# A change to a kernel

A Trainium2 kernel in raw Bass. Each change is traced through the code before it is run; then its result is given, and at the end why.

## The inputs

From the reference program:

~~~python
D_MODEL = 1024
BATCH = 1
SEQ = 512
DEPTH = 1
N_DIFF_HEADS = 4
DIFF_QK_DIM = 64
DIFF_V_DIM = 2 * DIFF_QK_DIM
DIFF_WIDTH = N_DIFF_HEADS * DIFF_V_DIM
N_RET_HEADS = 4
RET_QK_DIM = 64
RET_V_DIM = 2 * RET_QK_DIM
RET_WIDTH = N_RET_HEADS * RET_V_DIM
MIX_WIDTH = DIFF_WIDTH + RET_WIDTH
PROJ_SIZES = (
    N_DIFF_HEADS * 2 * DIFF_QK_DIM,
    N_DIFF_HEADS * 2 * DIFF_QK_DIM,
    DIFF_WIDTH,
    N_RET_HEADS * RET_QK_DIM,
    N_RET_HEADS * RET_QK_DIM,
    RET_WIDTH,
    RET_WIDTH,
)
PROJ_WIDTH = sum(PROJ_SIZES)
PROJ_SPLITS = tuple(int(s) for s in np.cumsum(PROJ_SIZES)[:-1])
ROPE_THETA = 10000.0
Q_BLOCK = 128
RET_CHUNK = 128
RMS_EPS = 1e-5
N_EXPERTS = 32
TOP_K = 4
D_FF_EXPERT = D_MODEL
SWIGLU_LIMIT = 7.0
SWIGLU_ALPHA = 1.702
MOE_BLOCK = 128
kernel_name = 'hybrid_diffattn_retention_moe'
_drawn_inputs = setup_inputs
def setup_inputs(seed: int = 0) -> dict:
    key = jax.random.key(seed)
    ks = jax.random.split(key, 20)
    f32 = jnp.float32
    L = DEPTH
    x = jax.random.normal(ks[0], (BATCH, SEQ, D_MODEL), f32)
    positions = jnp.broadcast_to(jnp.arange(SEQ, dtype=jnp.int32), (BATCH, SEQ))
    norm1_g = 1.0 + 0.02 * jax.random.normal(ks[1], (L, D_MODEL), f32)
    w_in = jax.random.normal(ks[2], (L, D_MODEL, PROJ_WIDTH), f32) * D_MODEL ** -0.5
    lambda_q1 = 0.1 * jax.random.normal(ks[3], (L, DIFF_QK_DIM), f32)
    lambda_k1 = 0.1 * jax.random.normal(ks[4], (L, DIFF_QK_DIM), f32)
    lambda_q2 = 0.1 * jax.random.normal(ks[5], (L, DIFF_QK_DIM), f32)
    lambda_k2 = 0.1 * jax.random.normal(ks[6], (L, DIFF_QK_DIM), f32)
    diff_norm_g = 1.0 + 0.02 * jax.random.normal(ks[7], (L, DIFF_V_DIM), f32)
    ret_norm_g = 1.0 + 0.02 * jax.random.normal(ks[8], (L, N_RET_HEADS, RET_V_DIM), f32)
    w_o = jax.random.normal(ks[9], (L, MIX_WIDTH, D_MODEL), f32) * MIX_WIDTH ** -0.5
    norm2_g = 1.0 + 0.02 * jax.random.normal(ks[10], (L, D_MODEL), f32)
    w_router = jax.random.normal(ks[11], (L, D_MODEL, N_EXPERTS), f32) * D_MODEL ** -0.5
    b_router = 0.01 * jax.random.normal(ks[12], (L, N_EXPERTS), f32)
    w_moe_in = jax.random.normal(ks[13], (L, N_EXPERTS, D_MODEL, 2 * D_FF_EXPERT), f32) * D_MODEL ** -0.5
    b_moe_in = 0.01 * jax.random.normal(ks[14], (L, N_EXPERTS, 2 * D_FF_EXPERT), f32)
    w_moe_out = jax.random.normal(ks[15], (L, N_EXPERTS, D_FF_EXPERT, D_MODEL), f32) * D_FF_EXPERT ** -0.5
    b_moe_out = 0.01 * jax.random.normal(ks[16], (L, N_EXPERTS, D_MODEL), f32)
    norm_f_g = 1.0 + 0.02 * jax.random.normal(ks[17], (D_MODEL,), f32)
    return {'x': x, 'positions': positions, 'norm1_g': norm1_g, 'w_in': w_in,
            'lambda_q1': lambda_q1, 'lambda_k1': lambda_k1,
            'lambda_q2': lambda_q2, 'lambda_k2': lambda_k2,
            'diff_norm_g': diff_norm_g, 'ret_norm_g': ret_norm_g, 'w_o': w_o,
            'norm2_g': norm2_g, 'w_router': w_router, 'b_router': b_router,
            'w_moe_in': w_moe_in, 'b_moe_in': b_moe_in,
            'w_moe_out': w_moe_out, 'b_moe_out': b_moe_out, 'norm_f_g': norm_f_g}
def setup_inputs(seed=0):
    import zlib
    import numpy as np
    out = dict(_drawn_inputs(seed))
    spreads = {}
    factors = {'lambda_q2': 8.0, 'b_moe_in': 8.0, 'b_moe_out': 8.0, 'norm_f_g': 2.881}
    for name, (base, spread) in spreads.items():
        noise = np.random.default_rng([zlib.crc32(name.encode()), seed]).standard_normal(out[name].shape)
        drawn = base * np.exp(spread * noise) if base else spread * noise
        out[name] = __import__('jax').numpy.asarray(drawn.astype(out[name].dtype))
    for name, factor in factors.items():
        out[name] = (out[name] * factor).astype(out[name].dtype)
    return out
~~~

## The kernel

This version passes the check below. Parts that the changes do not touch are left out, as marked.

~~~python
from contextlib import ExitStack
import math
import numpy as np
import concourse.bass as bass
from concourse import mybir
F32 = mybir.dt.float32
F32R = mybir.dt.float32r
BF16 = mybir.dt.bfloat16
I32 = mybir.dt.int32
U32 = mybir.dt.uint32
ALU = mybir.AluOpType
ACT = mybir.ActivationFunctionType
# ... lines 13 to 16 left out
NT = SEQ // P
KT = D // P
# ... lines 19 to 31 left out
TOPK = 4
FF = 1024
# ... lines 34 to 42 left out
QUARTERS = KT // 2
# ... lines 44 to 47 left out
SLOTS = P
MAX_PASSES = SEQ * TOPK // SLOTS + NE - 1
# ... lines 50 to 54 left out
NOWHERE = 2 * TOPK * SEQ
# ... lines 56 to 91 left out
def build(nc, x, positions, norm1_g, w_in, lambda_q1, lambda_k1, lambda_q2, lambda_k2, diff_norm_g,
# ... lines 93 to 95 left out
    with ctx:
        def sb(name, shape, dt=F32):
            return ctx.enter_context(nc.sbuf_tensor(name, shape, dt))
        def sem(name):
            return ctx.enter_context(nc.semaphore(name))
# ... lines 101 to 124 left out
        with nc.sbuf_tensor("operands", [P, 20480], F32R) as operands:
            pass
        work = sb("work", [P, 21504])
# ... lines 128 to 194 left out
        by_choice = w(4352, TOPK * NE).rearrange("p (e r) -> p e r", r=TOPK)
# ... lines 196 to 198 left out
        entry_space = w(11776, NT * TOPK * 4 + LIST_WORDS)
        entries = entry_space[:, 0:NT * TOPK * 4].bitcast(I32).rearrange("p (j r c) -> p j r c", j=NT, r=TOPK)
        def entry_row(i, r):
            a = ((NT - 1 - i) * TOPK + r) * 4
            return entry_space[:, a:a + LIST_WORDS].bitcast(I32)
        entry_at = w(19008, NT * TOPK).bitcast(I32).rearrange("p (i r) -> p i r", i=NT)
        of_rank = w(19024, TOPK * NE).rearrange("p (r e) -> p r e", r=TOPK)
        chosen = w(19152, 2 * TOPK * NE).rearrange("p (a r e) -> p a r e", a=2, r=TOPK)
        chosen_sum = w(19408, 2 * TOPK).rearrange("p (a r) -> p a r", a=2)
        nth = w(19416, TOPK)
# ... lines 209 to 238 left out
        b_in_parts = operands[:, 17920:17920 + FF]
        gf_row = w(12288, D)
        x_rows = w(13312, D)
        pick_bias = operands[:, 6144:6144 + 2 * SLOTS].rearrange("p (f t) -> p f t", f=2)
# ... lines 243 to 251 left out
        def tail_pair(i):
            return pair[(0, 1, 3, 2)[i]]
# ... lines 254 to 259 left out
        pair = [ctx.enter_context(nc.psum_tensor(f"pair{i}", [P, 2, 512], F32)) for i in range(4)]
        bank = [pair[i // 2][:, i % 2, :] for i in range(8)]
# ... lines 262 to 336 left out
        h2_ready = sem("h2_ready")
# ... lines 338 to 342 left out
        h2_stored = sem("h2_stored")
# ... lines 344 to 356 left out
        b_in_split = sem("b_in_split")
# ... lines 358 to 364 left out
        bias_out_ready = sem("bias_out_ready")
# ... lines 366 to 374 left out
        xT_lo_made = sem("xT_lo_made")
        pick_ready = sem("pick_ready")
# ... lines 377 to 383 left out
        experts_listed = sem("experts_listed")
# ... lines 385 to 430 left out
        def up_chunk(e, half, k):
            rows = of_expert(w_moe_in, e).rearrange("e (a k p) c -> a (e p) k c", p=P, a=QUARTERS)[k]
            return rows[:, :, half * HALF:(half + 1) * HALF]
        def down_chunk(e, k):
            return of_expert(w_moe_out, e).rearrange("e (a k p) c -> a (e p) k c", p=P, a=QUARTERS)[k]
# ... lines 436 to 460 left out
        def _(sp):
# ... lines 462 to 495 left out
            def one_pass(p):
                e, before = expert_of(p), expert_of(p - 1)
                for k in range(QUARTERS):
                    load(p, k, up_chunk(e, 0, k))
                for k in range(QUARTERS):
                    load(p, DOWN + k, down_chunk(before, k))
                for k in range(QUARTERS):
                    load(p, SECOND + k, up_chunk(e, 1, k))
            def first_load(n):
                sp.dma_start(raw[n], up_chunk(0, n // QUARTERS, n % QUARTERS)).then_inc(raw_full[n], 16)
# ... lines 506 to 519 left out
            for k in range(RAW - QUARTERS, QUARTERS):
# ... lines 521 to 527 left out
            for k in range(QUARTERS):
# ... lines 529 to 540 left out
        def _(pe):
# ... lines 542 to 590 left out
            def scores(u):
# ... lines 592 to 594 left out
                for m in range(2):
                    rows = slice(64 * m, 64 * m + 64)
                    n = (i + 1) * P
                    dst = pair[u % 2][:, m, 0:n]
                    pe.matmul(dst, qkT[rows, h, i * P:(i + 1) * P], qkT[rows, K_AT + h, 0:n],
                              start=True, stop=False, skip_group_check=True)
                for m in range(2):
                    mm = pe.matmul(pair[u % 2][:, m, i * P:(i + 1) * P], ident_bf[:, :], causal_bf[:, :],
# ... lines 603 to 664 left out
            def ret_kvs():
                pe.wait_ge(k_scaled, NT)
                for j in range(NT - 1):
                    for h in range(NH):
                        rows = slice(64 * (h % 2), 64 * (h % 2) + 64)
                        at_j = (j % 2) * 256 + (h // 2) * P
                        mm = pe.matmul(pair[0][rows, j // 2, at_j:at_j + P], proj[:, j, CRK + h * DQ:CRK + (h + 1) * DQ],
                                       proj[:, j, CRV + h * P:CRV + (h + 1) * P], start=True, stop=True)
                mm.then_inc(ret_kv, 1)
            def ret_score(i):
                if i == 3:
                    pe.wait_ge(ret_decayed, 1)
                for h in range(NH):
                    rows = slice(64 * (h % 2), 64 * (h % 2) + 64)
                    mm = pe.matmul(pair[ret_scores_at[i]][:, h % 2, (h // 2) * P:(h // 2 + 1) * P],
# ... lines 680 to 682 left out
            def ret_output(i):
# ... lines 684 to 689 left out
                for q in range(NH // 2):
                    dst = [pair[ret_out_at[i]][:, r, q * P:(q + 1) * P] for r in range(2)]
# ... lines 692 to 709 left out
            def mix_turn(i):
# ... lines 711 to 716 left out
                if i == NT - 1:
                    pe.wait_ge(bias_out_ready, 2)
# ... lines 719 to 730 left out
            def mix_high(i):
                dst = pair[1 + i % 2]
# ... lines 733 to 749 left out
            def mix_low(i):
                dst = pair[1 + i % 2]
# ... lines 752 to 805 left out
                mm.then_inc(place_ready, 1)
            def gate_transpose(i):
                pe.wait_ge(gate_parts_ready, 2 * (i + 1))
                pe.transpose(bank[4][0:3 * NE, (i - 2) * P:(i - 1) * P], gate_parts[:, i].rearrange("p a e -> p (a e)"),
                             ident).then_inc(gates_transposed, 1)
            def bias_product(i):
                pe.wait_ge(gateT_ready, i + 1)
                if i == 0:
                    pe.wait_ge(b_out_split, 1)
                pe.wait_ge(mixT_by_act, 2 * (i + 3))
                pe.wait_ge(mixT_by_dve, 2 * (i + 3))
                for f in range(2):
                    pe.matmul(pair[0][:, f, :], gateT[:, i * P:(i + 1) * P],
                              b_out_parts[:, f * 512:(f + 1) * 512], start=True, stop=True).then_inc(bias_out_product, 1)
            mix_turn(0)
            mix_high(0)
            mix_low(0)
            mix_turn(1)
            mix_high(1)
            router(0)
            mix_low(1)
            for i in range(2, NT):
                mix_turn(i)
                places(i - 2)
                mix_high(i)
                bias_product(i - 2)
                router(i - 1)
                mix_low(i)
            places(2)
            def first_rows(j):
                pe.wait_ge(first_slots_made, j + 1)
                pe.wait_ge(h2_ready, j + 1)
                if j == 0:
                    pe.wait_ge(x2_ready, 2 * NT)
                for k in range(KT):
                    if j == 0 and k == 3:
                        router_turned(NT - 1)
                    mm = pe.matmul(bank[4 + k // KH][:, k % KH * P:(k % KH + 1) * P], h2_row[:, j, k * P:(k + 1) * P],
                                   first_slots[:, j, :], start=(j == 0 and k % KH == 0), stop=(j == NT - 1),
                                   skip_group_check=True)
                    if j == NT - 1 and k % KH == KH - 1:
                        mm.then_inc(x_transposed, 1)
            router(3)
            first_rows(0)
            first_rows(2)
            places(3)
            for j in range(NT):
                mm = pe.matmul(bank[3][:, 64:64 + NE], ones_bf[:, :], picked_bf[:, j, :],
# ... lines 854 to 859 stand in the diff
                    pe.wait_ge(gathered, 16 * p)
                for k in range(KH):
                    mm = pe.transpose(bank[6 + a][:, k * P:(k + 1) * P],
                                      x_rows[:, (a * KH + k) * P:(a * KH + k + 1) * P], ident)
                mm.then_inc(x_transposed, 1)
            def product(p, j, dst, k0, left_hi, left_lo, start, stop):
                c = Step(p, j)
                pe.wait_ge(hi_made, c.number + 1)
                for k in range(2):
                    for f in range(2):
                        cols = slice(f * 512, (f + 1) * 512)
                        pe.matmul(dst[:, f, :], left_hi[:, k0 + k, :], hi[c.buffer][:, k, cols],
                                  start=(start and k == 0), stop=False)
                        pe.matmul(dst[:, f, :], left_lo[:, k0 + k, :], hi[c.buffer][:, k, cols],
                                  start=False, stop=False)
                pe.wait_ge(lo_made, c.number + 1)
                for k in range(2):
                    for f in range(2):
                        cols = slice(f * 512, (f + 1) * 512)
# ... lines 879 to 888 stand in the diff
                product(p, j, pair[2], 2 * k, actT_hi, actT_lo, k == 0, k == QUARTERS - 1)
            def act_transposes(p, g):
                pe.wait_ge(act_ready, p * 2 + (g + 1))
                for n in range(4):
                    mm = pe.transpose(bank[7][:, n * P:(n + 1) * P], act_rows[:, g, n * P:(n + 1) * P], ident)
                mm.then_inc(act_transposed, 1)
            def first_half(p):
                pe.wait_ge(pick_ready, p + 1)
                pe.wait_ge(half_read, p * 2 - 1)
                bias_of_half(0)
                pe.wait_ge(xT_lo_made, p * 2 + 1)
                up(p, 0, 0)
                up(p, 0, 1)
                pe.wait_ge(xT_lo_made, p * 2 + 2)
                up(p, 0, 2)
                act_transposes(p - 1, 1)
                up(p, 0, 3)
            def list_passes():
                pe.wait_ge(diag_ready, 1)
                pe.matmul(bank[6][:, 128:128 + 2 * (IN_TABLE)], ones_bf[:, :],
                          pass_diag.rearrange("p a n -> p (a n)"), start=True, stop=True).then_inc(pass_rows, 1)
            def second_half(p):
                pe.wait_ge(half_read, p * 2)
                bias_of_half(1)
                up(p, 1, 0)
                act_transposes(p, 0)
                if isinstance(p, int):
                    list_passes()
                up(p, 1, 1)
                if isinstance(p, int):
                    pe.wait_ge(table_ready, 2)
                x_transposes(p + 1, 0)
                up(p, 1, 2)
                pe.wait_ge(actT_lo_made, p * 2 + 1)
                x_transposes(p + 1, 1)
                up(p, 1, 3)
            def one_pass(p):
                first_half(p)
                pe.wait_ge(down_banks_free, p)
                pe.wait_ge(actT_lo_made, p * 2 - 1)
                down(p, DOWN, 0)
                down(p, DOWN + 1, 1)
                pe.wait_ge(actT_lo_made, p * 2)
# ... lines 932 to 947 stand in the diff
            up(0, 0, 3)
            pe.wait_ge(place_read, NT + 1)
            bias_of_half(1)
            up(0, 1, 0)
            act_transposes(0, 0)
            up(0, 1, 1)
            gate_transpose(2)
            gate_transpose(3)
            up(0, 1, 2)
            pe.wait_ge(actT_lo_made, 1)
            x_transposes(1, 0)
            x_transposes(1, 1)
            up(0, 1, 3)
            one_pass(1)
            load_pass_count(pe)
            by_pass(pe, one_pass, 2)
            done = after_last(pe)
            pe.wait_ge(down_banks_free, done)
            down(done, 0, 0)
            act_transposes(done - 1, 1)
            down(done, 1, 1)
            pe.wait_ge(actT_lo_made, done * 2)
            down(done, 2, 2)
            down(done, 3, 3)
            def residual_rows(i):
                for f in range(2):
                    cols = slice(f * 512, (f + 1) * 512)
                    pe.matmul(tail_pair(i)[:, f, :], ident, resid[:, i, cols], start=True, stop=False)
                    if i == NT - 1:
                        pe.matmul(tail_pair(i)[:, f, :], ident, sums[i][:, cols], start=False, stop=False)
                    pe.matmul(tail_pair(i)[:, f, :], gateT[:, i * P:(i + 1) * P], b_out_parts[:, f * 512:(f + 1) * 512],
                              start=False, stop=False)
            def last_rows(i, summed):
                for part, made in ((y_hi, y_hi_made), (y_lo, y_lo_made)):
                    high = made is y_hi_made
                    for f in range(2):
                        pe.wait_ge(made, f + 1)
                        if i == NT - 1:
                            pe.wait_ge(y_lo_made, 2)
                        mm = pe.matmul(tail_pair(i)[:, f, :], last_slots[:, i * P:(i + 1) * P], part[:, f, :],
                                       start=(high and not summed), stop=not high)
                        if not high:
                            mm.then_inc(last_product, 1)
            pe.wait_ge(gateT_ready, 3)
            pe.wait_ge(sum_ready, 1)
            residual_rows(2)
            pe.wait_ge(last_slots_ready, 1)
            last_rows(0, False)
# ... lines 996 to 1002 left out
        def _(act):
# ... lines 1004 to 1043 left out
            def exponentials(u):
# ... lines 1045 to 1048 left out
                for m in range(2):
                    act.activation(probs[:, b, m, 0:n], pair[b][:, m, 0:n], ACT.Exp, bias=row_bias[:, b, m:m + 1],
# ... lines 1051 to 1131 left out
            def ret_squares(i):
# ... lines 1133 to 1135 left out
                outputs = pair[(2, 3, 2, 3)[i]][:, :, 0:256].rearrange("p r (a c) -> p a r c", a=2)
# ... lines 1137 to 1171 left out
            act.copy(b_in_parts, b_in_rows).then_inc(biases_rounded, 1)
# ... lines 1173 to 1177 left out
            def make_hi(p, j):
                c = Step(p, j)
                act.wait_ge(raw_full[c.slot], c.fill * 16)
                if not (isinstance(c.number, int) and c.number < PARTS):
                    act.wait_ge(chunk_used, c.number + (1 - PARTS))
                act.copy(hi[c.buffer], raw[c.slot]).then_inc(hi_made, 1)
            def x_hi(p, a):
                act.wait_ge(x_transposed, p * 2 + (a + 1))
                first = isinstance(p, int) and p == 0
                if first:
                    act.wait_ge(h2_stored, 16 * (NT - 1))
                if a == 1 and not first:
                    act.wait_ge(chunk_used, Step(p, 0).number)
                act.copy(xT_hi[:, a * KH:(a + 1) * KH, :], bank[(4 if first else 6) + a].rearrange("p (k t) -> p k t", k=KH))\
                    .then_inc(xT_hi_made, 1)
            def sigmoid(p, g):
                last = Step(p, g * SECOND + QUARTERS - 1)
                act.wait_ge(chunk_used, last.number + 1)
                if not (isinstance(p, int) and p == 0 and g == 0):
                    act.wait_ge(act_ready, p * 2 + g)
                glu = pair[g].rearrange("p b (c a) -> p a b c", a=2)[:, 0]
                act.activation(sig.rearrange("p (b c) -> p b c", b=2), glu, ACT.Sigmoid, scale=SWI_ALPHA)\
                    .then_inc(sig_ready, 1)
            def act_hi(p, g):
                act.wait_ge(act_transposed, p * 2 + (g + 1))
                act.copy(actT_hi[:, g * KH:(g + 1) * KH, :], bank[7].rearrange("p (k t) -> p k t", k=KH))\
                    .then_inc(actT_hi_made, 1)
            def scale_rows(p, j):
                act.wait_ge(chunk_used, Step(p, j).number + 1)
                act.wait_ge(list_loaded, p * 16)
                act.activation(y_rows.rearrange("p (f c) -> p f c", f=2), pair[2][:, :, :], ACT.Copy, scale=gate_cur[:, 0:1])\
                    .then_inc(down_banks_free, 1)
            def one_pass(p):
                x_hi(p, 0)
                make_hi(p, 0)
                make_hi(p, 1)
                x_hi(p, 1)
                make_hi(p, 2)
                sigmoid(p - 1, 1)
                make_hi(p, 3)
                make_hi(p, 4)
                make_hi(p, 5)
                act_hi(p - 1, 1)
                make_hi(p, 6)
                sigmoid(p, 0)
                for j in range(7, 11):
                    make_hi(p, j)
                scale_rows(p, DOWN + 3)
                act_hi(p, 0)
                make_hi(p, 11)
            act.wait_ge(w_out_used, 5)
            make_hi(0, 0)
            turned_by_act(3)
            x2_norm(3)
            act.activation(stat[:, 55:56], eps_col[:, 0:1], ACT.Exp).then_inc(root_table, 1)
# ... lines 1233 to 1241 stand in the diff
            make_hi(0, 8)
            make_hi(0, 9)
            sigmoid(0, 0)
            make_hi(0, 10)
            act_hi(0, 0)
            make_hi(0, 11)
            one_pass(1)
            load_pass_count(act)
            by_pass(act, one_pass, 2)
            done = after_last(act)
            make_hi(done, 0)
            make_hi(done, 1)
            sigmoid(done - 1, 1)
            make_hi(done, 2)
            act_hi(done - 1, 1)
            make_hi(done, 3)
            root(48, 1, D, root_table)
            act.wait_ge(list_loaded, done * 16)
            act.wait_ge(chunk_used, Step(done, 3).number + 1)
            for f in range(2):
                act.activation(y_hi[:, f, :], pair[2][:, f, :], ACT.Copy, scale=gate_cur[:, 0:1]).then_inc(y_hi_made, 1)
            for i in range(NT):
                if i in BY_PE:
                    act.wait_ge(last_product, 2 * i + 2)
                    summed = tail_pair(i).rearrange("p f c -> p (f c)")
                else:
                    act.wait_ge(sum_ready, NT - 1 + 2 * (i + 1))
                    summed = resid[:, i, :]
                act.activation(junk_out, summed, ACT.Square, accum_out=stat[:, 52 + i:53 + i]).then_inc(sum_squared, 1)
                act.wait_ge(sum_squared, i + 1)
                root(52 + i, 1, D, sum_root)
        @block.vector
        def _(dve):
            chain = Chain(dve, dve_step)
            dve.memset(eps_col[:, :], EPS).then_inc(eps_set, 1)
            def w_in_lo(c):
                dve.wait_ge(w_hi_made, c + 1)
                s = c % PARTS
                dve.tensor_tensor(w_lo[s], w_raw[c % W_RAW], w_hi[s].bitcast(F32), ALU.subtract).then_inc(w_lo_made, 1)
            dve.wait_ge(positions_loaded, 16)
            dve.tensor_copy(pos_rows, pos_rows_i).then_inc(pos_rows_ready, 1)
            dve.wait_ge(rows_turned, 2)
            dve.tensor_copy(gain_cols[:, :], bank[7][:, 3 * P:3 * P + 2 * KT]).then_inc(cols_copied, 1)
            dve.tensor_copy(pos_f[:, :], bank[7][:, 3 * P + 2 * KT:3 * P + 2 * KT + NT]).then_inc(cols_copied, 1)
            dve.wait_ge(cols_copied, 2)
            for k in range(KT):
                dve.wait_ge(hT_hi_made, k + 1)
                dve.scalar_tensor_tensor(hT_lo[:, k, :], bank[k], g1_col[:, k:k + 1], hT_hi[:, k, :].bitcast(F32),
# ... lines 1290 to 1356 left out
            def maxima(u):
                b, n = u % 2, (u // NH + 1) * P
                dve.wait_ge(scores_ready, u + 1)
                dve.tensor_reduce(row_bias[:, b, :], pair[b][:, :, 0:n], AX_X, ALU.max, negate=True).then_inc(bias_ready, 1)
# ... lines 1361 to 1427 left out
            def decay(i):
                dve.wait_ge(ret_scores, i + 1)
                dve.tensor_tensor(st_s[:, i].rearrange("p r a n -> p r (a n)"), pair[(1, 2, 3, 1)[i]][:, :, 0:256],
                                  cst[:, C_DECAY:C_DECAY + 512].rearrange("p (r n) -> p r n", r=2), ALU.mult)\
                    .then_inc(ret_decayed, 1)
            def states():
                dve.wait_ge(ret_kv, 1)
                for j in range(NT - 1):
                    if j:
                        dve.wait_ge(state_ready, 2 * j)
                    for a in range(2):
                        at_j = (j % 2) * 256 + a * P
                        kv = pair[0][:, j // 2, at_j:at_j + P]
# ... lines 1441 to 1449 left out
            def gate(i):
                outputs = pair[(2, 3, 2, 3)[i]][:, :, 0:256].rearrange("p r (a c) -> p a r c", a=2)
# ... lines 1452 to 1498 left out
            def place_entries(i):
                chain(dve.tensor_tensor(slot_of[:, i, :], within[:, i, :], expert_base, ALU.add))
                chain.settle()
                for a, of_expert_at in enumerate((slot_of, gates)):
                    chain(dve.tensor_tensor(chosen[:, a], of_rank, of_expert_at[:, i, :].unsqueeze(1).to_broadcast([P, TOPK, NE]),
                                            ALU.mult))
                chain.settle()
                chain(dve.tensor_reduce(chosen_sum, chosen, AX_X, ALU.add))
                chain.settle()
                dve.tensor_copy(entry_at[:, i, :], chosen_sum[:, 0, :]).then_inc(entries_ready, 1)
                dve.tensor_copy(entries[:, NT - 1 - i, :, 2].bitcast(F32), chosen_sum[:, 1, :]).then_inc(entries_ready, 1)
                dve.wait_ge(entries_ready, 2 * (i + 1))
# ... lines 1511 to 1524 left out
            def add_bias(i):
                for f in range(2):
# ... lines 1527 to 1530 left out
                    dve.tensor_tensor(half, half, pair[0][:, f, :], ALU.add).then_inc(bias_out_ready, 1)
# ... lines 1532 to 1538 left out
            def add_to_residual(i):
                dve.wait_ge(wo_done, i + 1)
                for f in range(2):
                    half = resid[:, i, f * 512:(f + 1) * 512]
                    dve.tensor_tensor(half, half, pair[1 + i % 2][:, f, :], ALU.add).then_inc(x2_ready, 1)
# ... lines 1544 to 1558 left out
            def choose(i):
# ... lines 1560 to 1570 left out
                chain(dve.tensor_tensor(by_choice, expert_id.unsqueeze(2).to_broadcast([P, NE, TOPK]),
                                        top8_i[:, 0:TOPK].unsqueeze(1).to_broadcast([P, NE, TOPK]), ALU.is_equal))
# ... lines 1573 to 1576 left out
            def weigh(i):
# ... lines 1578 to 1585 left out
                chain(dve.tensor_tensor(of_rank, rank.unsqueeze(1).to_broadcast([P, TOPK, NE]),
                                        nth.unsqueeze(2).to_broadcast([P, TOPK, NE]), ALU.is_equal))
# ... lines 1588 to 1602 left out
            for i in range(1, NT - 1):
# ... lines 1604 to 1607 left out
                place_entries(i - 1)
# ... lines 1609 to 1615 left out
                if i == 1:
                    split_gates(1)
                    dve.wait_ge(biases_rounded, 2)
                    for low in (slice(NE, 2 * NE), slice(3 * NE, 4 * NE)):
                        dve.tensor_tensor(b_in_parts[low, :], b_in_rows[low, :], b_in_parts[low, :].bitcast(F32),
                                          ALU.subtract).then_inc(b_in_split, 1)
# ... lines 1622 to 1625 left out
            place_entries(NT - 2)
# ... lines 1627 to 1632 left out
            def make_lo(p, j):
                c = Step(p, j)
                dve.wait_ge(hi_made, c.number + 1)
                dve.tensor_tensor(lo[c.buffer], raw[c.slot], hi[c.buffer].bitcast(F32), ALU.subtract).then_inc(lo_made, 1)
            def x_lo(p, a):
# ... lines 1638 to 1640 left out
                dve.tensor_tensor(xT_lo[:, tiles, :], bank[(4 if first else 6) + a].rearrange("p (k t) -> p k t", k=KH),
                                  xT_hi[:, tiles, :].bitcast(F32), ALU.subtract).then_inc(xT_lo_made, 1)
            def swiglu(p, g):
                glu, shifted = (pair[g].rearrange("p b (c a) -> p a b c", a=2)[:, a] for a in range(2))
# ... lines 1645 to 1669 left out
                chain(dve.tensor_scalar(earlier, cum_passes, pass_number, None, ALU.is_le))
                chain.settle()
                chain(dve.tensor_reduce(pass_col[:, 0:1], earlier, AX_X, ALU.add))
                chain(dve.tensor_tensor(n_passes, earlier, cum_passes, ALU.mult))
                chain.settle()
                chain(dve.tensor_reduce(pass_col[:, 1:2], n_passes, AX_X, ALU.max))
                chain(dve.tensor_tensor(pass_col[:, 0:1], pass_col[:, 0:1], pass_col[:, 3:4], ALU.add))
                chain.settle()
                chain(dve.scalar_tensor_tensor(pass_col[:, 2:3], pass_number, 1.0, pass_col[:, 1:2], ALU.add, ALU.subtract))
                chain.settle()
                chain(dve.tensor_scalar(pass_col[:, 2:3], pass_col[:, 2:3], 0.0, float(SEQ // SLOTS - 1), ALU.max, ALU.min))
                chain.settle()
                near = cst[:, C_IDENT:C_IDENT + IN_TABLE]
                chain(dve.tensor_scalar(pass_diag[:, 0, :], near, pass_col[:, 0:1], float(NE - 1), ALU.mult, ALU.min))
                dve.tensor_scalar(pass_diag[:, 1, :], near, pass_col[:, 2:3], None, ALU.mult).then_inc(diag_ready, 1)
            def list_passes():
                dve.wait_ge(pass_rows, 1)
                chain(dve.tensor_scalar(pass_step, bank[6][0:1, 128 + IN_TABLE:128 + 2 * IN_TABLE], float(SLOTS), None, ALU.mult))
                chain.settle()
                chain(dve.scalar_tensor_tensor(pass_list[:, :], bank[6][0:1, 128:128 + IN_TABLE], float(SEQ), pass_step,
                                               ALU.mult, ALU.add))
                dve.tensor_copy(pass_expert[:, :], bank[6][0:1, 128:128 + IN_TABLE]).then_inc(table_ready, 1)
                dve.wait_ge(table_ready, 2)
                chain.settle()
            def one_pass(p):
                x_lo(p, 0)
                make_lo(p, 0)
                make_lo(p, 1)
                x_lo(p, 1)
                make_lo(p, 2)
                swiglu(p - 1, 1)
                make_lo(p, 3)
                make_lo(p, 4)
                make_lo(p, 5)
                act_lo(p - 1, 1)
                make_lo(p, 6)
                swiglu(p, 0)
                make_lo(p, 7)
                if isinstance(p, int):
                    count_passes()
                make_lo(p, 8)
                make_lo(p, 9)
                if isinstance(p, int):
                    list_passes()
                make_lo(p, 10)
                act_lo(p, 0)
                make_lo(p, 11)
            weigh(NT - 1)
# ... lines 1718 to 1727 stand in the diff
            split_gates(2)
            split_gates(3)
            make_lo(0, 10)
            act_lo(0, 0)
            copy_gates(2)
            make_lo(0, 11)
            dve.wait_ge(gateT_ready, 3)
            dve.sem_inc(down_banks_free, 1)
            one_pass(1)
            load_pass_count(dve)
            start = chain.n
            chain.n = 0
            def counted_pass(p):
                chain.before = start + (p - 2) * STEPS_PER_PASS
                one_pass(p)
                assert chain.n == STEPS_PER_PASS, chain.n
            by_pass(dve, counted_pass, 2)
            done = after_last(dve)
            chain.before, chain.n = start + (done - 2) * STEPS_PER_PASS, 0
            make_lo(done, 0)
            make_lo(done, 1)
            swiglu(done - 1, 1)
            make_lo(done, 2)
            def add_sums(i):
                dve.wait_ge(rows_loaded[i], 32)
                dve.wait_ge(bias_out_ready, 4)
                dve.tensor_tensor(resid[:, i, :], resid[:, i, :], sums[i], ALU.add).then_inc(sum_ready, 1)
            act_lo(done - 1, 1)
            make_lo(done, 3)
            chain = Chain(dve, tail_step)
            dve.wait_ge(list_loaded, done * 16)
            chain(dve.tensor_copy(last_dest, dest_cur))
            dve.wait_ge(tokens_named, 13)
            chain.settle()
            dve.tensor_scalar(last_slots, token_row, last_dest, None, ALU.is_equal).then_inc(last_slots_ready, 1)
            for i in (2, 0, 1):
                add_sums(i)
            for f in range(2):
                dve.wait_ge(y_hi_made, f + 1)
                dve.scalar_tensor_tensor(y_lo[:, f, :], pair[2][:, f, :], gate_cur[:, 0:1], y_hi[:, f, :].bitcast(F32),
                                         ALU.mult, ALU.subtract).then_inc(y_lo_made, 1)
            dve.wait_ge(sum_ready, NT - 1)
            def add_last(i):
                for f in range(2):
                    dve.wait_ge(last_product, 2 * i + f + 1)
                    half = resid[:, i, f * 512:(f + 1) * 512]
                    dve.tensor_tensor(half, half, tail_pair(i)[:, f, :], ALU.add).then_inc(sum_ready, 1)
            dve.wait_ge(gf_loaded, 16)
# ... lines 1776 to 1787 left out
        def _(pool):
# ... lines 1789 to 1796 left out
                g = proj[:, i, CRG:PROJ]
                pool.wait_ge(silu_sig, i + 1)
                pool.tensor_tensor(g, g, mix[:, i, 512:D], ALU.mult).then_inc(silu_done, 1)
            pool.wait_ge(const_loaded, 48)
            pool.wait_ge(qk_transposed, 12)
            for h in range(NH):
                k_rows = proj[:, :, CRK + h * DQ:CRK + (h + 1) * DQ]
                pool.tensor_scalar(k_rows, k_rows, cst[:, C_KDEC + h:C_KDEC + h + 1], None, ALU.mult).then_inc(k_scaled, 1)
            pool.wait_ge(proj_ready, NT * NBLOCK)
            pool.dma_start(g2_row, for_all_partitions(norm2_g[0])).then_inc(late_loaded[0], 16)
            pool.dma_start(w_router_sb, w_router.rearrange("a (k p) e -> (a p) k e", p=P)).then_inc(late_loaded[1], 16)
            with nc.allow_non_contiguous_dma(reason="a norm's weights by columns"):
                pool.dma_start(g2_col, norm2_g.rearrange("a (k p) -> p (a k)", p=P)).then_inc(late_loaded[1], 16)
            for n in range(4):
                pool.dma_start(b_in_rows[n * NE:(n + 1) * NE, :].rearrange("e (g c) -> e g c", g=2), b_in_of(n // 2))\
                    .then_inc(late_loaded[2], 16)
            for n in range(3):
                pool.dma_start(b_out_rows[n * NE:(n + 1) * NE, :], b_moe_out[0]).then_inc(late_loaded[3], 16)
            pool.wait_ge(late_loaded[1], 32)
            pool.tensor_tensor(w_router_sb, w_router_sb, g2_col.unsqueeze(2).to_broadcast([P, KT, NE]), ALU.mult)\
                .then_inc(router_scaled, 1)
            pool.wait_ge(late_loaded[2], 64)
            pool.tensor_scalar(b_in_rows[:, 1::2], b_in_rows[:, 1::2], 1.0, None, ALU.add).then_inc(b_in_shifted, 1)
            pool.wait_ge(ret_gated, NT)
            pool.wait_ge(ret_root, NT)
            pool.memset(entry_space[:, 0:NT * TOPK * 4], 0.0).then_inc(tokens_named, 1)
            pool.memset(entry_space[:, NT * TOPK * 4:], 0.0).then_inc(tokens_named, 1)
            pool.wait_ge(tokens_named, 1)
            for a in range(2):
                pool.iota(entries[:, :, :, a], [[-P, NT], [0, TOPK]], base=(NT - 1) * P, channel_multiplier=1)\
                    .then_inc(tokens_named, 1)
            pool.iota(nth, [[1, TOPK]], base=1, channel_multiplier=0,
                      allow_small_or_imprecise_dtypes=True).then_inc(tokens_named, 1)
            pool.iota(expert_base, [[SEQ, NE]], base=-1, channel_multiplier=0,
                      allow_small_or_imprecise_dtypes=True).then_inc(tokens_named, 1)
            pool.iota(expert_id, [[1, NE]], base=0, channel_multiplier=0,
                      allow_small_or_imprecise_dtypes=True).then_inc(tokens_named, 1)
            pool.iota(pass_number, [[1, 1]], base=-NE, channel_multiplier=1,
                      allow_small_or_imprecise_dtypes=True).then_inc(tokens_named, 1)
            pool.memset(ones_row, 1.0).then_inc(tokens_named, 1)
            pool.iota(slot_number, [[1, SLOTS]], base=1, channel_multiplier=0,
                      allow_small_or_imprecise_dtypes=True).then_inc(tokens_named, 1)
            pool.iota(token_number, [[P, NT]], base=-NOWHERE, channel_multiplier=1,
                      allow_small_or_imprecise_dtypes=True).then_inc(tokens_named, 1)
            pool.wait_ge(tokens_named, 11)
            pool.memset(expert_rows, 0.0).then_inc(experts_listed, 1)
            for n in range(4):
                pool.wait_ge(experts_listed, n + 1)
                pool.tensor_copy(expert_rows[n * NE:(n + 1) * NE, n // 2, :],
                                 cst[n * NE:(n + 1) * NE, C_IDENT + n * NE:C_IDENT + (n + 1) * NE]).then_inc(experts_listed, 1)
            pool.wait_ge(experts_listed, 5)
            def place_entries(i):
                pool.wait_ge(entries_ready, 2 * (i + 1))
                for r in range(TOPK):
                    pool.indirect_dma_start(out=lists_dram, in_=entry_row(i, r), in_offset=None,
                                            out_offset=bass.IndirectOffsetOnAxis(ap=entry_at[:, i, r:r + 1], axis=0))\
                        .then_inc(entries_placed, 16)
            pool.wait_ge(entries_cleared, 16 * CLEAR_PARTS)
            for i in range(NT - 2):
                place_entries(i)
            pool.wait_ge(wo_done, NT)
            pool.memset(x_rows, 0.0).then_inc(tokens_named, 1)
            pool.wait_ge(tokens_named, 12)
            def expert_of(p):
                if isinstance(p, int) and p < NE:
                    return p
                return pool.value_load(at(pass_expert, p), min_val=0, max_val=NE - 1)
            def list_of(p):
                if isinstance(p, int) and p < NE:
                    return lists_dram[p * SEQ:p * SEQ + SLOTS, :]
                row = pool.value_load(at(pass_list, p), min_val=0, max_val=LIST_ROWS - SLOTS)
                return lists_dram[bass.ds(row, SLOTS), :]
            def pick(p, e):
                if not (isinstance(p, int) and p == 0):
                    pool.wait_ge(chunk_used, Step(p - 1, SECOND).number + 1)
                    pool.sem_inc(pool_passed, 1)
                col = expert_rows[:, :, e:e + 1] if isinstance(e, int) else expert_rows[:, :, bass.ds(e, 1)]
                pool.tensor_copy(pick_bias, col.to_broadcast([P, 2, SLOTS])).then_inc(pick_ready, 1)
            def load_tokens(p, n):
                if n is None:
                    pool.wait_ge(gathered, 16 * p - 16)
                    pool.sem_inc(pool_passed, 1)
                c = n or 0
                pool.dma_start(token_next[:, c:c + 1], list_of(p)[:, 0:1]).then_inc(tokens_loaded, 16)
            def load_list(p):
                if not (isinstance(p, int) and p == 0):
                    pool.wait_ge(scattered, p * 16)
                    pool.sem_inc(pool_passed, 1)
                pool.dma_start(list_cur[:, :], list_of(p)[:, 1:3]).then_inc(list_loaded, 16)
            def gather(p, n=0):
                if isinstance(p, int) and p == 1:
                    pool.wait_ge(place_read, NT + 1)
                else:
                    pool.wait_ge(tokens_loaded, 16 * p - 16)
                pool.wait_ge(x_transposed, 2 * p)
                pool.sem_inc(pool_passed, 1)
                pool.indirect_dma_start(out=x_rows, out_offset=None, in_=h2_dram,
                                        in_offset=bass.IndirectOffsetOnAxis(ap=token_next[:, n:n + 1], axis=0),
                                        bounds_check=SEQ - 1, oob_is_err=False).then_inc(gathered, 16)
            def scatter(p):
                pool.wait_ge(down_banks_free, p + 2)
                pool.sem_inc(pool_passed, 1)
                pool.indirect_dma_start(out=sums_dram, in_=y_rows, in_offset=None,
                                        out_offset=bass.IndirectOffsetOnAxis(ap=dest_cur, axis=0),
                                        bounds_check=SEQ - 1, oob_is_err=False, compute_op=ALU.add).then_inc(scattered, 16)
            def one_pass(p):
                following = expert_of(p + 1)
                scatter(p - 1)
                pick(p + 1, following)
                load_list(p)
                load_tokens(p + 2, None)
# ... lines 1908 to 1917 stand in the diff
                pool.dma_start(gf_row, for_all_partitions(norm_f_g)).then_inc(gf_loaded, 16)
                pool.wait_ge(entries_placed, 16 * NT * TOPK)
                load_tokens(2, None)
                load_list(0)
                following = expert_of(1)
                pick(1, following)
                gather(2)
                pool.iota(token_row, [[1, SEQ]], base=0, channel_multiplier=0,
                          allow_small_or_imprecise_dtypes=True).then_inc(tokens_named, 1)
                pool.wait_ge(sums_cleared, 16 * NT)
                one_pass(1)
                load_pass_count(pool)
                by_pass(pool, one_pass, 2)
                done = after_last(pool)
                pool.wait_ge(gathered, 16 * (done + 1))
_INS = ["x", "positions", "norm1_g", "w_in", "lambda_q1", "lambda_k1", "lambda_q2", "lambda_k2", "diff_norm_g",
        "ret_norm_g", "w_o", "norm2_g", "w_router", "b_router", "w_moe_in", "b_moe_in", "w_moe_out", "b_moe_out",
        "norm_f_g"]
def kernel(**inputs):
    import numpy as _np
    import concourse.bacc as _bacc
    from concourse import mybir as _mybir
    from concourse.bass_utils import run_bass_kernel_spmd as _run
    nc = _bacc.Bacc("TRN2", target_bir_lowering=False, num_devices=1)
    arrays, args = {}, []
    for name in _INS:
        a = _np.ascontiguousarray(inputs[name])
        arrays[f"in_{name}"] = a
        args.append(nc.dram_tensor(f"in_{name}", a.shape, _mybir.dt.from_np(a.dtype), kind="ExternalInput").ap())
    out = nc.dram_tensor("out", (1, SEQ, D), F32, kind="ExternalOutput").ap()
    build(nc, *args, out)
    r = _run(nc, [arrays], core_ids=[0])
    return r.results[0]["out"]
~~~

## The check

Each version is built for the chip and then run in the instruction-level simulator with its race detector on. The run must end, and the outputs must be finite and agree with the reference within bounds. A version can fail by a data race, a semaphore race, a deadlock, NaN or inf, wrong values, a read of memory that it has not written, or a refusal by the build. The simulator fills memory that was never written with NaN and refuses most reads of bytes that still belong to an earlier tile. The race detector takes semaphore waits and drains, with what follows from them, as order. Queue order serves between TensorE's matmuls and transposes, except in the row-tile case below; on another engine it does not order a compute instruction's write after an earlier compute instruction's read, whatever the distance. It also counts as data races, when nothing orders them, two engines on one PSUM bank and 32-partition quadrant, reads included; two matmuls from different row tiles of one tiling mode into one bank and quadrant; and two Pool instructions in which different Q7 cores both read or both write the same 16 partitions, the cores being counted from each operand's start partition. A wait on an engine's compute instruction covers its earlier compute instructions. Most reads of SBUF or PSUM bytes last written under another tensor's name are refused, padding included.

## Change 1, to the kernel above

~~~diff
--- before.py
+++ after.py
@@ -854,6 +854,14 @@
                                start=(j == 0), stop=(j == NT - 1))
             mm.then_inc(place_ready, 1)
             first_rows(1)
+            def bias_of_half(g):
+                for f in range(2):
+                    pe.matmul(pair[g][:, f, :], pick_bias[:, f, :], b_in_parts[:, g * 512:(g + 1) * 512],
+                              start=True, stop=False)
+            pe.wait_ge(b_in_split, 2)
+            pe.wait_ge(bias_out_ready, 4)
+            pe.wait_ge(pick_ready, 1)
+            bias_of_half(0)
             first_rows(3)
             def x_transposes(p, a):
                 if a == 0:
@@ -879,10 +887,6 @@
                         mm = pe.matmul(dst[:, f, :], left_hi[:, k0 + k, :], lo[c.buffer][:, k, cols],
                                        start=False, stop=(stop and k == 1))
                 mm.then_inc(chunk_used, 1)
-            def bias_of_half(g):
-                for f in range(2):
-                    pe.matmul(pair[g][:, f, :], pick_bias[:, f, :], b_in_parts[:, g * 512:(g + 1) * 512],
-                              start=True, stop=False)
             def up(p, g, k):
                 product(p, g * SECOND + k, pair[g], 2 * k, xT_hi, xT_lo, False, k == QUARTERS - 1)
             def down(p, j, k):
@@ -932,16 +936,12 @@
                 down(p, DOWN + 2, 2)
                 down(p, DOWN + 3, 3)
                 second_half(p)
-            pe.wait_ge(b_in_split, 2)
-            pe.wait_ge(bias_out_ready, 4)
-            pe.wait_ge(pick_ready, 1)
-            bias_of_half(0)
+            pe.wait_ge(xT_lo_made, 1)
+            up(0, 0, 0)
             pe.wait_ge(table_ready, 1)
             for j in range(NT):
                 mm = pe.matmul(bank[3][:, P:P + 1], second_slots[:, j, :], token_number[:, j:j + 1], start=(j == 0), stop=(j == NT - 1))
             mm.then_inc(place_ready, 1)
-            pe.wait_ge(xT_lo_made, 1)
-            up(0, 0, 0)
             up(0, 0, 1)
             pe.wait_ge(xT_lo_made, 2)
             up(0, 0, 2)
@@ -1233,9 +1233,9 @@
             exponents(3)
             make_hi(0, 1)
             act.wait_ge(h2_ready, NT)
-            make_hi(0, 2)
             x_hi(0, 0)
             x_hi(0, 1)
+            make_hi(0, 2)
             act.wait_ge(root_table, 4)
             act.activation(stat[:, 55:56], eps_col[:, 0:1], ACT.Sigmoid).then_inc(root_table, 1)
             make_hi(0, 3)
@@ -1718,10 +1718,12 @@
             place_entries(NT - 1)
             x_lo(0, 0)
             x_lo(0, 1)
+            make_lo(0, 0)
+            make_lo(0, 1)
             dve.wait_ge(place_ready, NT + 2)
             dve.tensor_scalar(token_next[:, 1:2], bank[3][:, P:P + 1], float(NOWHERE), None, ALU.add).then_inc(place_read, 1)
-            for j in range(QUARTERS):
-                make_lo(0, j)
+            make_lo(0, 2)
+            make_lo(0, 3)
             make_lo(0, 8)
             swiglu(0, 0)
             make_lo(0, 9)
@@ -1908,10 +1910,10 @@
                 gather(p + 2)
             with nc.allow_non_contiguous_dma(reason="a few hundred words"):
                 pool.wait_ge(experts_listed, 5)
+                pick(0, 0)
                 place_entries(NT - 2)
                 pool.wait_ge(place_ready, NT)
                 pool.wait_ge(h2_stored, 16 * (NT - 1))
-                pick(0, 0)
                 pool.wait_ge(last_h2_stored, 16)
                 gather(1, 1)
                 place_entries(NT - 1)
~~~

### Trace

1. The hunks, in order.
 - PE: `bias_of_half` is defined earlier. Its first call (banks 0 and 1) and three waits (`b_in_split` 2, `bias_out_ready` 4, `pick_ready` 1) move between `first_rows(1)` and `first_rows(3)`.
 - PE: the old definition goes.
 - PE: the old call goes. `up(0,0,0)` with `xT_lo_made` 1 now precedes the `second_slots` product into `bank[3]` column 128.
 - ACT: `make_hi(0,2)` moves behind both `x_hi` calls.
 - DVE: `make_lo(0,0)` and `(0,1)` move ahead of the `place_ready` NT+2 wait.
 - Pool: `pick(0,0)`, writing `pick_bias` (operands words 6144 to 6399), moves ahead of `place_entries(2)` and the `place_ready` and `h2_stored` waits.

2. Can PE hang on `pick_ready` 1? Pool reaches `pick(0,0)` after `wo_done` 4, `tokens_named` 12 and `experts_listed` 5. `mix_low(3)` and the other PE output work lie before the new call. For p=0, `pick` skips its `chunk_used` wait. No Pool wait in that stretch needs `first_rows(3)`. In the old place, Pool would first have waited for `place_ready` 4, issued by `places(3)`, also earlier on PE. No cycle.

3. Are `bias_out_ready` 4 and `b_in_split` 2 reachable? `add_bias` increments once per half, so two calls give 4, matching `bias_product(0)` and `(1)` for i=2,3. The splits are two increments at i=1 on DVE. Neither needs `first_rows(3)`.

4. Banks 0 and 1: is anything still reading them? The last printed writer is `bias_product(1)`, and its readers in `add_bias` end at `bias_out_ready` 4. `first_rows` writes banks 4 and 5, the expert count and the second-slot product `bank[3]`. The start=True clears bits only in banks 0 and 1, as the Trainium skill's PSUM page states for the zero region, so the partial sums open in 4 and 5 keep theirs. The bias stays until `up(0,0,0)`, which accumulates with start=False. `first_rows(3)` between them targets other banks.

5. Operands of the early bias: `b_in_parts` is covered by `b_in_split` 2, whose DVE producer waited `biases_rounded` 2. `pick_bias` is covered by `pick_ready` 1. Expert 0's columns of `expert_rows` are complete at `experts_listed` 5.

6. What did `pick(0,0)` lose? `place_ready` 4 covered PE through `places(3)`, hence `router(3)`, `first_rows(0)` and `first_rows(2)`. `h2_stored` 48 covered three stores. Does any of these read operands words 6144 to 6399? The placements of `h2_row`, `first_slots` and the router operands are left out. `wo_done` 4 still orders all output-projection products before the write. Remaining risk: an overlay read by the router or first-row products. No printed line shows one.

7. ACT order: `hi_made` was 1,2,3 for chunks 0,1,2 and remains so. `x_hi(0,0)` waits `x_transposed` 1 from `first_rows(3)`, which needs neither chunk 2 nor anything later on ACT; `h2_ready` 4 is waited just before. `x_hi(0,1)` waits 2, from the same call's k=7. The `h2_stored` 48 wait stays in `x_hi`.

8. DVE: `make_lo(0,0)` needs `hi_made` 1 and `make_lo(0,1)` needs 2, both from ACT before `x_hi`. `xT_lo_made` reaches 2 first. Then PE's `up(0,0,0)` gets `hi_made` 1, `xT_lo_made` 1 and `lo_made` 1, finishes, and issues the second-slot product, giving `place_ready` 6. DVE waits for that only after its two low parts. The circular wait that the new PE order might create is thus broken. `make_lo(0,2)` needs `hi_made` 3, now after `x_hi`; ACT waits for nothing from DVE's place read there except `root_table`, already its own counter.

9. Could lo[0] or lo[1] overlie `second_slots` or `token_number`, read later by PE? The removed order for those reads is real. Earlier PE reads remain ordered through `x_transposed` 2, the high copies and `x_lo(0,1)`. `token_number` and `second_slots` addresses are left out, so no overlap is shown.

10. Pool later: `gather(1,1)` waits `place_read` 5. That now follows `up(0,0,0)`, which needs raw chunk 0 and no Pool action. `x_transposed` 2 is also independent. `place_entries(3)` follows as before. `bias_of_half(1)` still waits `place_read` 5, so `bank[3]` has been read before pair[1] is overwritten.

11. Weighing: semaphore totals are unchanged, the waits resolve, and PSUM ownership holds. The riskiest access is the early Pool write of `pick_bias`; `pool.wait_ge(wo_done, NT)` closes it against the projection, while a router-time overlay stays unseen. Second is the early lo write beside `second_slots`. A pass is the forecast, with a data race as the alternative.

Verdict before the run: it passes the check (chance of passing: 70 in 100).

### Result

The version failed with a data race.

~~~text
RaceCondition: Single-core race (core 0)
WRITE(operands) without proper synchronization with prior op READ(work) that updates h2_stored to 48, but this WRITE only waited on h2_stored >= 0. The prior op is SDMA packets on HWDGE queue of SP (qSPDynamicHW) engines 0,1,2,3,4,5,6,7,8,9,10,11,12,13,14,15 (#40 on engine 0).
Prior Instruction I-120 :  SP DMACopy wait:S[h2_ready]>=3 out=[dt.float32@h2_rows_set+262144:[[1024, 128], [1, 1024]]] in=[dt.float32@work_set+6144:[[21504, 128], [1, 1024]]] queue=qSPDynamicHW mode=Copy oob_is_err=True cce_op=AluOpType.bypass single_packet=False ant_dge_precooked=True  update:S[h2_stored]+=16
Current Instruction I-4458 :  PL TensorCopy wait:S[experts_listed]>=5 out=[dt.float32r@operands_set+6144:[[20480, 128], [1, 256]]] in=[dt.float32@work_set+21128:[[21504, 128], [32, 2], [0, 128]]]  update:S[pick_ready]++1
~~~

## Trying a fix

The message sets Pool's I-4458, which writes `operands` words 6144 to 6399 after `experts_listed` 5, against SP's I-120. I-120 reads `work` words 6144 to 7167 and stores them from element 262144 of the row store, 256 rows of 1024, hence token tile 2; it brings `h2_stored` to 48. The `operands` block closes with `pass` before `work` is allocated, so both share bytes. I-4458 is `pick(0, 0)`, which the change put ahead of the wait for 48. The same likely bytes are read by `first_rows(2)`, covered by the lost `place_ready` 4 because `places(3)` follows it on PE. A repair can supply both waits before the write. Returning only this call behind them leaves the order of Pool's list placements and waits untouched.

~~~diff
--- before.py
+++ after.py
@@ -1911,8 +1911,8 @@
             with nc.allow_non_contiguous_dma(reason="a few hundred words"):
                 pool.wait_ge(experts_listed, 5)
-                pick(0, 0)
                 place_entries(NT - 2)
                 pool.wait_ge(place_ready, NT)
                 pool.wait_ge(h2_stored, 16 * (NT - 1))
+                pick(0, 0)
                 pool.wait_ge(last_h2_stored, 16)
                 gather(1, 1)
~~~

The write again follows 48 on `h2_stored` and 4 on `place_ready`, closing the store and the product reads. PE now waits for `pick_ready` 1 before `first_rows(3)`, but `places(3)` precedes that wait, and of the h2 rows the three stores need only `h2_ready` 3, so no cycle appears. Semaphore counts stay. A hidden second fault remains possible in the early low parts or in banks 0 and 1, whose other users are partly left out. Chance of passing: 77 in 100.

The patched version passed the check.

The run confirms the cure; it was simulated, not run on a chip. Both waits precede the write again, but it does not show that `place_ready` 4 was needed. The forecast's "the three stores need only `h2_ready` 3" rests on SP lines left out; the message prints only the wait of the third store, I-120. Given up is the whole Pool hunk: the pick again follows `place_entries(NT - 2)`, so PE's earlier bias waits for it too. The other hunks stay, none tested alone.

## Why change 1 failed

The Trainium skill's DMA page gives the rule: of a transfer's semaphore values, only the full increment says that all its data has landed, and by then its source has been read. Before the change, `pool.wait_ge(h2_stored, 16 * (NT - 1))` gave Pool that order; `wo_done`, `tokens_named` and `experts_listed` do not count the store. A chip could be harmed: the store could send the bias selector's ones and zeros to the h2 rows that `gather` later reads as tokens.

The trace in hindsight. Step 6 went wrong. It asked the right question about words 6144 to 6399, then set the risk aside with "No printed line shows one", and named only the router and first-row products, not the SP stores that `h2_stored` counts.

The address of `h2_row` is left out, but printed lines pointed at the overlap. `operands` is released before `work` is allocated. The old code put the wait for `h2_stored` 48, three stores of 16 each, before the pick and the wait for `last_h2_stored` after it, although `gather(1, 1)` needs both. Step 7 saw that the wait for 48 stays in `x_hi`, where it precedes the write of `xT_hi`, yet drew nothing from it.

The k=0 and k=1 products of `first_rows(2)` likely read the very words of `pick_bias`, so a read on PE was likely unordered too; no run tested that alone.

Step 10 says `up(0,0,0)` needs "no Pool action"; it follows the `pick_ready` wait. Nor is `x_transposed` 2 "independent" of Pool, as that step says: `first_rows(3)`, which raises it, now follows the same wait. Neither closes a cycle, since `pick(0,0)` comes before `gather(1,1)` on Pool. The lo overlay suspected in step 9 is not what the message reports, and the patched version passes with those low parts still early.

To carry over. When a write is moved above a semaphore wait in a kernel whose SBUF tensors overlay each other, list every earlier access that the wait orders, directly or through what precedes it, the reads of DMA stores included, and treat the old position of the wait as evidence that the written bytes may be theirs.
